# A change to a kernel

A Trainium2 kernel in Tile. Each change is traced through the code before it is run; then its result is given, and at the end why.

## The inputs

From the reference program:

~~~python
D_MODEL = 1024
BATCH = 1
SEQ = 512
DEPTH = 1
D_MIX = 2 * D_MODEL
D_CONV = D_MIX // 2
D_LRU = D_MIX - D_CONV
CONV_GROUPS = 8
LRU_HEADS = 8
LRU_HEAD_DIM = D_LRU // LRU_HEADS
CONV_KERNEL = 31
SHORT_CONV = 4
LRU_C = 8.0
D_IN = 3 * D_CONV + 2 * D_LRU
EPS = 1e-6
N_META = 16
GRID_W = 64
Q_BLOCK = 128
ROPE_THETA = 10000.0
MLA_HEADS = 4
Q_LORA = 256
KV_LORA = 128
NOPE_DIM = 128
ROPE_DIM = 64
V_DIM = 128
QK_DIM = NOPE_DIM + ROPE_DIM
GQA_HEADS = 4
GQA_KV_HEADS = 2
GQA_DIM = 128
AXIAL_HALF = GQA_DIM // 2
MLA_WIDTH = MLA_HEADS * V_DIM
GQA_WIDTH = GQA_HEADS * GQA_DIM
MIX_WIDTH = MLA_WIDTH + GQA_WIDTH
IN_SPLITS = (Q_LORA, KV_LORA, ROPE_DIM, GQA_HEADS * GQA_DIM, GQA_KV_HEADS * GQA_DIM, GQA_KV_HEADS * GQA_DIM)
IN_COLS = sum(IN_SPLITS)
IN_OFFSETS = tuple(int(o) for o in np.cumsum(IN_SPLITS)[:-1])
N_EXPERTS = 32
TOP_K = 4
D_FF = D_MODEL
SWIGLU_LIMIT = 7.0
SWIGLU_ALPHA = 1.702
RMS_EPS = 1e-6
LN_EPS = 1e-5
DEEPNORM_ALPHA = (2.0 * DEPTH) ** 0.25
def setup_inputs(seed=0):
    out = dict(first_inputs(seed))
    for name, value in second_inputs(seed + 1).items():
        if name != "x":
            out[name + "_2"] = value
    return out
def setup_inputs(seed=0):
    import zlib
    import numpy as np
    out = dict(_drawn_inputs(seed))
    spreads = {}
    factors = {'dw_b': 4.444,
     'cln_b': 6.888,
     'pw2_b': 3.803,
     'br': 8.0,
     'bi': 4.67,
     'g_q_a_2': 4.67,
     'g_q_gqa_2': 5.606,
     'g_k_gqa_2': 5.089,
     'b_router_2': 3.538,
     'b_gate_up_2': 8.0,
     'b_down_2': 6.41,
     'ln2_b_2': 2.853}
    for name, (base, spread) in spreads.items():
        noise = np.random.default_rng([zlib.crc32(name.encode()), seed]).standard_normal(out[name].shape)
        drawn = base * np.exp(spread * noise) if base else spread * noise
        out[name] = __import__('jax').numpy.asarray(drawn.astype(out[name].dtype))
    for name, factor in factors.items():
        out[name] = (out[name] * factor).astype(out[name].dtype)
    return out
~~~

## The kernel

This version passes the check below. Parts that the changes do not touch are left out, as marked.

~~~python
from contextlib import ExitStack
import numpy as np
import concourse.bass as bass
import concourse.tile as tile
from concourse import mybir
from concourse._compat import with_exitstack
F32 = mybir.dt.float32
F32R = mybir.dt.float32r
BF16 = mybir.dt.bfloat16
I32 = mybir.dt.int32
AF = mybir.ActivationFunctionType
OP = mybir.AluOpType
PSUM = bass.MemoryType.PSUM
DRAM = bass.MemoryType.DRAM
D = 1024
S = 512
NM = 16
NK = S + NM
HK = NK // 2
# ... lines 20 to 29 left out
def _tables():
    f = np.float32
    inv = (f(10000.0) ** (-np.arange(0, 64, 2, dtype=f) / f(64))).astype(f)
    pos = np.concatenate([np.arange(NM, NK), np.arange(NM)]).astype(f)
# ... lines 34 to 47 left out
    sq = np.zeros((128, 5, 128), f)
    sq[:, 0] = np.eye(128, dtype=f)
    sq[p, 1, swap] = 1.0
    sq[:, 2] = (p[:, None] < p[None, :])
    sq[:, 3] = p[None, :] + f(BIG)
    sq[:, 4, 0] = p
    sq[:, 4, 1:33] = np.arange(32)[None, :]
    sq[:, 4, 33:65] = (p[:, None] % 32 == np.arange(32)[None, :])
    sq[:, 4, 65] = p % 32
    return {"t_rope": np.ascontiguousarray(rope.astype(f)), "t_sq": sq}
class Weights:
    def __init__(self, nc, pools, slots):
        self.nc, self.slots = nc, list(slots)
        self.parts = [(pools, f"wpart{i}") for i in range(2)]
        self.todo, self.raw, self.part = [], [], []
    def add(self, *loads, split=True, n=2048):
        self.todo.append((loads, split, n))
    def issue(self):
        if not self.todo:
            return
        loads, split, n = self.todo.pop(0)
        pool, tag = slot = self.slots.pop(0)
        t = pool.tile([128, 2048], F32, tag=tag, name="wraw", bufs=1)
        for view, src in loads:
            self.nc.sync.dma_start(out=view(t), in_=src)
        self.raw.append((t, split, n, slot))
# ... lines 74 to 76 left out
    def split(self):
        t, s, n, slot = self.raw.pop(0)
        if not s:
            self.part.append((t, slot))
            return
        self.slots.append(slot)
        pool, tag = slot = self.parts.pop(0)
        self.parts.append(slot)
        hi = pool.tile([128, 2048], F32R, tag=tag + "h", name="whi", bufs=1)
        lo = pool.tile([128, 2048], F32R, tag=tag + "l", name="wlo", bufs=1)
        self.nc.scalar.copy(out=hi[:, :n], in_=t[:, :n])
        self.nc.vector.tensor_tensor(out=lo[:, :n], in0=t[:, :n], in1=hi[:, :n].bitcast(F32), op=OP.subtract)
        self.part.append((hi, lo))
        self.issue()
    def release(self, slot):
        self.slots.append(slot)
        self.issue()
    def ahead(self, n):
        while len(self.part) < n and self.raw:
            self.split()
    def get(self, ahead=1):
        self.ahead(1 + ahead)
        return self.part.pop(0)
@with_exitstack
def block_kernel(ctx, tc, A, out, dbg=None, upto=99):
# ... lines 102 to 110 left out
    wp = ctx.enter_context(tc.tile_pool(name="wp", bufs=3))
    msch = ctx.enter_context(ExitStack())
    msch.enter_context(tc.manual_schedule())
    def psa(name="pa", shape=(128, 512)):
        return ps.tile(list(shape), F32, tag="a", name=name, bufs=4)
    def pss(name="pss"):
        return ps.tile([128, 2, 512], F32, tag="s", name=name, bufs=2)
# ... lines 118 to 122 left out
    def split(pl, src, shape, tag, bufs=None, hi_engine=None):
        hi = pl.tile(shape, F32R, tag=tag + "h", name=tag + "h", bufs=bufs)
        lo = pl.tile(shape, F32R, tag=tag + "l", name=tag + "l", bufs=bufs)
        split_to(hi, lo, src)
        return hi, lo
    def split_to(hi, lo, src):
        act.copy(out=hi, in_=src)
        dve.tensor_tensor(out=lo, in0=src, in1=hi.bitcast(F32), op=OP.subtract)
    def bcast(v, pl, tag, bufs=None):
# ... lines 132 to 135 left out
    W = Weights(nc, wp, [(wp, f"wraw{i}") for i in range(RAW)])
# ... lines 137 to 145 left out
    for c in range(8):
        W.add(*[(lambda t, q_=q_: k8(t)[:, :, 128 * q_:128 * q_ + 128],
                 w_in[:, 1024 * q_ + 128 * c:1024 * q_ + 128 * c + 128].rearrange("(k p) n -> p k n", p=128))
                for q_ in range(2)])
    def add_gates(i):
        W.add(*[(lambda t, q_=q_: t[:, 256 * q_:256 * q_ + 256].rearrange("p (h e) -> p h e", h=2),
                 A[w][0, 2 * i:2 * i + 2].rearrange("h p e -> p h e")) for q_, w in enumerate(("wr", "wi"))], split=False)
# ... lines 153 to 156 left out
    for i in range(4):
        add_cols(w_in, 4096 + 256 * i)
        W.add((kn(2, 1024), mod_w[256 * i:256 * i + 256, 2048:3072].rearrange("(k p) n -> p k n", p=128)), split=False)
# ... lines 160 to 177 left out
    for hf in range(2):
        for g in (1, 0):
            W.add((kn(4, 512), w_o[512 * g:512 * g + 512, 512 * hf:512 * hf + 512]
                   .rearrange("(k p) n -> p k n", p=128)))
    b_gu, b_dn = A["b_gate_up_2"][0], A["b_down_2"][0]
    for src, n in ((b_gu, 2 * D), (b_dn, D)):
        W.add(*[(lambda t, q_=q_, n=n: t[32 * q_:32 * q_ + 32, 0:n], src) for q_ in range(2)], split=False)
    w_gu, w_dn = A["w_gate_up_2"][0], A["w_down_2"][0]
    NI = NE + NXS
    G, DN = [(0, q_) for q_ in range(4)] + [(1, q_) for q_ in range(4)], [(2, q_) for q_ in range(4)]
# ... lines 188 to 190 left out
    def add_pass(n, of):
        for e, g, q_ in passes(n):
            gu, dn = of(e)
            w = dn if g == 2 else gu[:, 1024 * g:1024 * g + 1024]
            W.add((kn(2, 1024), w[256 * q_:256 * q_ + 256, :].rearrange("(k p) n -> p k n", p=128)))
# ... lines 196 to 198 left out
    pB = st.enter_context(tc.tile_pool(name="pB", bufs=1))
# ... lines 200 to 215 left out
    ident = sq5[:, 0, :]
    def row_load(i, r0, src):
        pool.dma_start(out=R[r0:r0 + src.shape[0], i, :], in_=src)
# ... lines 219 to 241 left out
    act.activation(out=ss[:, 4:8], in_=ss[:, 0:4], func=AF.Sqrt, scale=1.0 / D, bias=eps[:, 0:1])
    dve.reciprocal(out=ss[:, 8:12], in_=ss[:, 4:8])
    C = const.tile([128, 4, 128], F32, name="C")
    def columns(i):
        pt = psa("ptr")
        pe.transpose(pt[:, 0:128], R[:, i, :], ident)
        act.copy(out=C[:, i, :], in_=pt[:, 0:128])
# ... lines 249 to 252 left out
    g_q_a, g_kv_a, g_q_g, g_k_g = col(8, 2, 3), col(10, 1, 3), col(11, 1, 3), col(12, 1, 3)
# ... lines 254 to 257 left out
    V = const.tile([128, 12, 8], F32, name="V")
    ca, sA, sB, cvec, ncvec = V[:, 0], V[:, 1], V[:, 2], V[:, 3], V[:, 4]
    ptc = psa("ptc")
    pe.transpose(ptc[:, 0:8], Rc, ident[0:8, 0:8])
# ... lines 262 to 273 left out
    for k in range(8):
        pt = psa("ptx")
        for i in range(4):
            pe.transpose(pt[:, 128 * i:128 * i + 128], xt[i][:, 128 * k:128 * k + 128], ident)
        act.copy(out=nT[:, k, :], in_=pt)
# ... lines 279 to 281 left out
    pm = psa("pm")
    for hf in range(2):
        mod_add(7, 1024 * hf, 1024 * hf + 1024)
        for m in range(8 * hf, 8 * hf + 8):
# ... lines 286 to 289 left out
    hh = pB.tile([128, 8, S], F32R, tag="hh", name="hh")
    hl = pB.tile([128, 8, S], F32R, tag="hl", name="hl")
    for k in range(8):
        if k % 2:
            act.activation(out=nT[:, k, :], in_=nT[:, k, :], func=AF.Identity, scale=sA[:, k:k + 1], bias=sB[:, k:k + 1])
# ... lines 295 to 297 left out
        split_to(hh[:, k, :], hl[:, k, :], nT[:, k, :])
        if k == 2:
            W.ahead(1)
    for k in range(8):
        dump(f"hT{k}", nT[:, k, :])
    pX.close()
    stY = ExitStack()
    pY = stY.enter_context(tc.tile_pool(name="pY", bufs=1, side="right"))
    pA = stA.enter_context(tc.tile_pool(name="pA", bufs=1))
    z, t_, q, po, tm = V[:, 5], V[:, 6], V[:, 7], V[:, 8], V[:, 9]
    dve.tensor_scalar(out=tm, in0=lam, scalar1=-1.0, scalar2=None, op0=OP.mult)
    dve.tensor_tensor(out=z, in0=lam, in1=tm, op=OP.min)
    act.activation(out=z, in_=z, func=AF.Exp)
    dve.tensor_scalar(out=po, in0=z, scalar1=2.0, scalar2=None, op0=OP.add)
    dve.reciprocal(out=po, in_=po)
    dve.tensor_tensor(out=t_, in0=z, in1=po, op=OP.mult)
    dve.tensor_tensor(out=q, in0=t_, in1=t_, op=OP.mult)
    dve.tensor_scalar(out=po, in0=q, scalar1=1.0 / 17, scalar2=1.0 / 15, op0=OP.mult, op1=OP.add)
    for n in (13, 11, 9, 7, 5, 3, 1):
        dve.tensor_tensor(out=po, in0=po, in1=q, op=OP.mult)
        dve.tensor_scalar(out=po, in0=po, scalar1=1.0 / n, scalar2=None, op0=OP.add)
    dve.tensor_tensor(out=po, in0=po, in1=t_, op=OP.mult)
    dve.tensor_scalar(out=tm, in0=tm, scalar1=0.0, scalar2=None, op0=OP.max)
    dve.scalar_tensor_tensor(out=tm, in0=po, scalar=2.0, in1=tm, op0=OP.mult, op1=OP.add)
    dve.tensor_scalar(out=cvec, in0=tm, scalar1=-LRU_C, scalar2=None, op0=OP.mult)
    dve.tensor_scalar(out=ncvec, in0=tm, scalar1=LRU_C, scalar2=None, op0=OP.mult)
    bg = []
    def drain(n):
        for _ in range(min(n, len(bg))):
            bg.pop(0)()
    def proj(o, w, m, xs, nk, n):
        (wh, wl) = w
        wv = [t[:, :nk * n].rearrange("p (k n) -> p k n", k=nk) for t in (wh, wl)]
        for k in range(nk):
            mm3(o, [t[:, k, 128 * m:128 * m + 128] for t in wv], [t[:, k, :] for t in xs], k == 0, k == nk - 1)
    acc = pY.tile([128, 8, NK], F32, tag="acc", name="acc")[:, :, 0:S]
# ... lines 334 to 339 stand in the diff
        return ylru[:, c, :]
    VV = 13
    def vv(name):
        return pA.tile([128, S + 32], F32, tag="vv", name=name, bufs=VV)
    vt = {}
    def conv31(c):
        v, st_ = vt[c], {}
        def start():
            st_["o"] = acc[:, c, :] if c in POOL_CONV else pss("pc")[:, 0, :]
            act.activation(out=st_["o"], in_=v[:, 30:30 + S], func=AF.Identity, scale=dw_col(30, c),
# ... lines 350 to 356 stand in the diff
            dve.scalar_tensor_tensor(out=acc[:, c, :] if j == 29 else st_["o"], in0=v[:, j:j + S], scalar=dw_col(j, c),
                                     in1=st_["o"], op0=OP.mult, op1=OP.add)
        if c in POOL_CONV:
            start()
            for j in range(30):
                tap(j)
        else:
            bg.append(start)
            bg.extend((lambda j=j: tap(j)) for j in range(30))
    for c in range(8):
        w = W.get(1)
        pcv, pcg = psa("pcv"), psa("pcg")
        proj(pcv, w, 0, (hh, hl), 8, 256)
        proj(pcg, w, 1, (hh, hl), 8, 256)
        sg = pA.tile([128, S], F32, tag="sg", name="sg", bufs=2)
        act.activation(out=sg, in_=pcg, func=AF.Sigmoid)
        drain(DR_V)
        v = vt[c] = vv("v")
        dve.memset(v[:, 0:30], 0.0)
        dve.tensor_tensor(out=v[:, 30:30 + S], in0=pcv, in1=sg, op=OP.mult)
        conv31(c)
    for c in range(8):
        dump(f"v{c}", vt[c][:, 30:30 + S])
    xs_, xsp, ixs = {}, {}, {}
    lxb = pA.tile([128, 2, S + 4], F32, tag="lx", name="lx")
    def lru_in(p):
        wx = W.get(1)
        for m in range(2):
            c = 2 * p + m
            plx = psa("plx")
# ... lines 387 to 393 stand in the diff
            for j in range(3):
# ... lines 395 to 401 stand in the diff
        g = pB.tile([128, 2, 512], F32R, tag="hm", name="gw")
        split_to(g[:, 0, :], g[:, 1, :], t[:, 0:512])
        W.release(slot)
        W.ahead(1)
        gw.append((g[:, 0, :], g[:, 1, :]))
    def lru_gates(p):
        wri = gw.pop(0)
        for c in (2 * p, 2 * p + 1):
            pr, pi = psa("pr"), psa("pi")
            mm3(pr, [t[:, 128 * (c % 2):128 * (c % 2) + 128] for t in wri], xsp[c], True, True)
            mm3(pi, [t[:, 256 + 128 * (c % 2):384 + 128 * (c % 2)] for t in wri], xsp[c], True, True)
            ix = ixs[c] = vv("ixs")[:, 0:S]
            act.activation(out=r8[:, c, :], in_=pr, func=AF.Sigmoid, bias=br[:, c:c + 1])
            act.activation(out=ix, in_=pi, func=AF.Sigmoid, bias=bi[:, c:c + 1])
            drain(DR_G)
            dve.tensor_tensor(out=ix, in0=ix, in1=xs_[c], op=OP.mult)
    t2 = {}
    def lru_a(cs):
        for c in cs:
            t2[c] = vv("t2")[:, 0:S]
            act.activation(out=t2[c], in_=r8[:, c, :], func=AF.Tanh, scale=ncvec[:, c:c + 1])
            act.activation(out=r8[:, c, :], in_=r8[:, c, :], func=AF.Exp, scale=cvec[:, c:c + 1])
            sqa = pA.tile([128, S], F32, tag="sg", name="sqa", bufs=2)
            act.activation(out=sqa, in_=r8[:, c, :], func=AF.Square)
            dve.scalar_tensor_tensor(out=t2[c], in0=sqa, scalar=1.0, in1=t2[c], op0=OP.add, op1=OP.mult)
    def lru_b(cs):
        for c in cs:
            act.activation(out=t2[c], in_=t2[c], func=AF.Sqrt)
        for c in cs:
            dve.tensor_tensor(out=ixs[c], in0=ixs[c], in1=t2[c], op=OP.mult)
            dve.tensor_tensor_scan(out=t2[c], data0=r8[:, c, :], data1=ixs[c], initial=0.0, op0=OP.mult, op1=OP.add)
# ... lines 433 to 435 left out
    def gate_acc(i):
        wg, slot = W.get(0)
# ... lines 438 to 443 left out
        W.release(slot)
        W.ahead(1)
    def silu_proj(dst, i, mid=None, beside=None):
        w = W.get(1)
        for m in range(2):
# ... lines 449 to 451 left out
            p_ = psa("pcs")
            proj(p_, w, m, (hh, hl), 8, 256)
# ... lines 454 to 461 left out
    gacc = pA.tile([128, 2, S + 4], F32, tag="lx", name="gacc").rearrange("p a b -> p (a b)")[:, 0:D]
# ... lines 463 to 470 left out
    pmu = pss("pmu")[:, 0, :]
# ... lines 472 to 479 left out
    W.ahead(3)
    pst_ = pss("pvar")[:, 0, :]
# ... lines 482 to 488 left out
    act.activation(out=cst[:, 1, :], in_=cst[:, 0, :], func=AF.Sqrt, scale=1.0 / D, bias=eps[:, 0:1])
# ... lines 490 to 492 left out
    prs = pss("prs")[:, 0, :]
    def normal(c):
        dve.tensor_tensor(out=acc[:, c, :], in0=acc[:, c, :], in1=prs, op=OP.mult)
        act.activation(out=acc[:, c, :], in_=acc[:, c, :], func=AF.Silu, scale=ncg[:, c:c + 1], bias=cln_b[:, c:c + 1])
    def chs(c):
        split_to(ch[:, c, :], cl[:, c, :], acc[:, c, :])
    def spread(m):
        if m == 0:
            for i in range(4):
                pe.matmul(prs[:, 128 * i:128 * i + 128], cst[:, 1, i:i + 1].to_broadcast([128, 128]), ident,
# ... lines 503 to 506 left out
    ch = pB.tile([128, 8, S], F32R, tag="hh", name="ch")
    cl = pB.tile([128, 8, S], F32R, tag="hl", name="cl")
# ... lines 509 to 515 left out
    yc = pY.tile([128, 8, NK], F32, tag="acc", name="yc")[:, :, 0:S]
    def yparts(u):
        ys = []
        for n in (2 * u, 2 * u + 1):
            src = yc[:, n, :] if n < 8 else ylru[:, n - 8, :]
            ys.append([pA.tile([128, S + 32], F32R, tag="vv", name="yb", bufs=VV)[:, 0:S] for _ in range(2)])
            split_to(*ys[-1], src)
        return ys
    for i in range(4):
        w = W.get(1)
        pps = [psa("pp"), psa("pp")]
        wv = [t.rearrange("p (k n) -> p k n", k=8) for t in w]
        for k in range(8):
            for m in range(2):
                mm3(pps[m], [t[:, k, 128 * m:128 * m + 128] for t in wv], [t[:, k, :] for t in (ch, cl)], k == 0, k == 7)
# ... lines 531 to 538 left out
            lru_y(range(4, 8))
    ys = yparts(0)
    for c in range(8):
        dump(f"yc{c}", yc[:, c, :])
        dump(f"ylru{c}", ylru[:, c, :])
    vec = pA.tile([128, 4, D], F32, tag="r8", name="vec")
    gb, fin, leg, leb = [vec[:, i, :] for i in range(4)]
    for t, v in ((gb, A["mod_b"][0, 2048:3072]), (fin, A["final_g"]), (leg, A["ln_emb_g_2"]), (leb, A["ln_emb_b_2"])):
        pool.dma_start(out=t, in_=bass.AP(tensor=v.tensor, offset=v.offset, ap=[[0, 128], [1, D]]))
    for hf in range(2):
        pg = pss("pg")[:, 0, :]
        pe.matmul(pg, ones, gacc[:, 512 * hf:512 * hf + 512], start=True, stop=True)
        dve.scalar_tensor_tensor(out=gb[:, 512 * hf:512 * hf + 512], in0=pg, scalar=1.0,
                                 in1=gb[:, 512 * hf:512 * hf + 512], op0=OP.add, op1=OP.add)
    pO = pA
    x2 = pB.tile([128, 4, D], F32, tag="hl", name="x2")
    pool.dma_start(out=x2, in_=x_in.rearrange("(i p) d -> p i d", p=128))
    def ln_stats(pl, src, n, dst, e):
        bs = pl.tile([128, 2, 6], F32, tag="bs", name="bs", bufs=2)
        for q_ in range(2):
            dve.bn_stats(out=bs[:n, q_, :], in_=src[:, 512 * q_:512 * q_ + 512])
        mv = pl.tile([128, 2], F32, tag="mv", name="mv", bufs=2)
        dve.bn_aggr(out=mv[:n], in_=bs[:n])
        act.activation(out=dst[:, 0:1], in_=mv[:n, 1:2], func=AF.Sqrt, bias=eps[:n, e:e + 1])
        dve.reciprocal(out=dst[:, 0:1], in_=dst[:, 0:1])
        dve.scalar_tensor_tensor(out=dst[:, 1:2], in0=mv[:n, 0:1], scalar=-1.0, in1=dst[:, 0:1],
                                 op0=OP.mult, op1=OP.mult)
    def affine(t, n, g, b):
        dve.tensor_tensor(out=t, in0=t, in1=g[:n], op=OP.mult)
        dve.tensor_tensor(out=t, in0=t, in1=b[:n], op=OP.add)
    hm = pB.tile([NM, D], F32, tag="hm", name="hm")
# ... lines 570 to 585 stand in the diff
        ys[u + 1] = yparts(u + 1)
        if u == 4:
            ys[6] = yparts(6)
        for i in range(4):
            out_mm(u, w, ys[u], i)
        if u == 2:
# ... lines 592 to 599 stand in the diff
    hT = [pY.tile([128, 8, NK], F32R, tag=t, name=n) for t, n in (("acc", "hTh"), ("ylru", "hTl"))]
    def emb(i):
        hi_, t = h[:, i, :], ss[:, 16 + 8 * i:24 + 8 * i]
# ... lines 603 to 616 stand in the diff
        act.activation(out=t[:, 5:6], in_=t[:, 5:6], func=AF.Sqrt, bias=eps[:, 1:2])
# ... lines 618 to 643 stand in the diff
    split_to(hT[0][:, :, S:], hT[1][:, :, S:], pt[:, 0:128].rearrange("p (k n) -> p k n", k=8))
    stA.close()
    st1 = ExitStack()
    p1 = st1.enter_context(tc.tile_pool(name="p1", bufs=1))
    pG = st1.enter_context(tc.tile_pool(name="pG", bufs=1))
    scr = pB.tile([128, 8, S], F32, tag="hl", name="scr").rearrange("p a b -> p (a b)")
# ... lines 650 to 663 stand in the diff
        free.extend(ts)
    permr = const.tile([128, 128], F32R, name="permr")
    act.copy(out=permr, in_=sq5[:, 1, :])
    def wide(p):
        return p[:, :, 0:HK]
    def w2(t):
        return t.rearrange("p (a n) -> p a n", a=2)
    def zproj(w, n, cols, meta):
# ... lines 672 to 682 stand in the diff
        return o
    def cslice(c0):
        return lambda t: t[:, c0:c0 + 128]
    stat = const.tile([128, 2, 40], F32, name="stat")
    pool.memset(stat, 1.0)
    sums = psa("sums")
    def colsum(c0, sq, ntile):
        for i in range(ntile):
            m = 128 if i < 4 else NM
            pe.matmul(sums[0:m, 8 * i + c0:8 * i + c0 + 1], sq[:, 128 * i:128 * i + m], ones[:, 0:1],
                      start=True, stop=True)
    def swapped(parts, n):
        if n == S:
            o = psa("psw")
            pe.matmul(o, permr, parts[0], start=True, stop=False)
            pe.matmul(o, permr, parts[1], start=False, stop=True)
            return o
        o = pss("psw")
        for q_ in range(2):
            sl_ = slice(HK * q_, HK * q_ + HK)
            pe.matmul(o[:, q_, 0:HK], permr, parts[0][:, sl_], start=True, stop=False)
            pe.matmul(o[:, q_, 0:HK], permr, parts[1][:, sl_], start=False, stop=True)
        return wide(o)
    def shp(ap, n):
        return ap[:, 0:S] if n == S else w2(ap[:, 0:NK])
    def cosines(zc, n, tab):
        pool.tensor_tensor(out=zc[:, 0:n], in0=zc[:, 0:n], in1=rope[:, 2 * tab, 0:n], op=OP.mult)
    def rotate(zc, parts, n, tab):
        sw = swapped(parts, n)
        t1 = take()
        dve.tensor_tensor(out=shp(t1, n), in0=sw, in1=shp(rope[:, 2 * tab + 1, :], n), op=OP.mult)
        dve.tensor_tensor(out=zc[:, 0:n], in0=zc[:, 0:n], in1=t1[:, 0:n], op=OP.add)
        give(t1)
    def normed(zc, c0):
        o = pss("pbc")
        for i in range(5):
            m = 128 if i < 4 else NM
            f0 = 128 * i
            while f0 < 128 * i + m:
                f1 = min(128 * i + m, HK if f0 < HK else NK)
                q_ = f0 // HK
                pe.matmul(o[:, q_, f0 - HK * q_:f1 - HK * q_],
                          stat[0:m, 1, 8 * i + c0:8 * i + c0 + 1].to_broadcast([m, 128]),
                          ident[0:m, f0 - 128 * i:f1 - 128 * i], start=True, stop=True)
                f0 = f1
        dve.tensor_tensor(out=w2(zc[:, 0:NK]), in0=w2(zc[:, 0:NK]), in1=wide(o), op=OP.mult)
    def stat_rsqrt(c0):
        for lo_, hi_, m in ((0, 4, 128), (4, 5, NM)):
            src, d0, d1 = [t.rearrange("p (i c) -> p i c", c=8)[:, :, c0:c0 + 1] for t in
                           (sums[0:m, 8 * lo_:8 * hi_], stat[0:m, 0, 8 * lo_:8 * hi_], stat[0:m, 1, 8 * lo_:8 * hi_])]
            act.activation(out=d0, in_=src, func=AF.Sqrt, bias=eps[0:m, 0:1])
            dve.reciprocal(out=d1, in_=d0)
    def taken(src, n, gain, scale):
        t = take()
        act.activation(out=shp(t, n), in_=src, func=AF.Copy, scale=gain)
        if scale is None:
            return t
        sq = take()
        act.activation(out=shp(sq, n), in_=src, func=AF.Square, scale=scale)
        return t, sq
    R128 = 128.0 ** -0.5
    QC = 64
    kgp, qgp, qa, kr, kvn, wz = [None] * 2, [None] * 4, [None] * 2, [None], [None], [None]
    def unit(m):
        if m == 0:
            wz[0] = W.get(1)
        return wz[0]
    vg = [pG.tile([128, 5, 256], F32R, tag=t, name=t) for t in ("vgh", "vgl")]
# ... lines 751 to 763 stand in the diff
        colsum(1 + g, sq, 5)
        give(sq)
        stat_rsqrt(1 + g)
        rotate(t, kp, NK, 1)
        yield
        normed(t, 1 + g)
# ... lines 770 to 776 stand in the diff
        stat_rsqrt(0)
        yield
        normed(t, 0)
# ... lines 780 to 786 stand in the diff
        rotate(t, kr[0], NK, 0)
        split_to(kr[0][0], kr[0][1], t)
        give(t)
    def g_qa(m):
        t, sq = taken(zproj(unit(m), 256, cslice(128 * m), False), S, g_q_a[:, m:m + 1], 1.0 / 16)
        qa[m] = split(p1, t[:, 0:S], [128, S], f"qa{m}")
        give(t)
        yield
        colsum(QC + m, sq, 4)
        give(sq)
    def g_qg(hd):
        t, sq = taken(zproj(unit(hd % 2), 256, cslice(128 * (hd % 2)), False), S, g_q_g, R128)
        qp = qgp[hd] = split(pG, t[:, 0:S], [128, S], f"qg{hd}")
        cosines(t, S, 1)
        yield
        colsum(QC + 2 + hd, sq, 4)
        give(sq)
        rotate(t, qp, S, 1)
        split_to(qp[0], qp[1], t[:, 0:S])
        give(t)
    def staggered(gens):
        live = []
        while gens or live:
            if gens:
                live.insert(0, gens.pop(0))
            live = [g for g in live if next(g, live) is not live]
    qr, qn_, kn_, vm = [None] * 2, [None] * 4, [None] * 4, [None] * 2
    def g_qr(pair):
        pq = psa("pqr")
        for k in range(2):
            mm3(pq, [t[:, k, 512 + 128 * pair:640 + 128 * pair] for t in wqv], qa[k], k == 0, k == 1)
        t = taken(pq, S, 1.0, None)
        qp = qr[pair] = split(p1, t[:, 0:S], [128, S], f"qr{pair}")
        cosines(t, S, 0)
        yield
        rotate(t, qp, S, 0)
        split_to(qp[0], qp[1], t[:, 0:S])
        give(t)
    def latent_values(pair, ks=range(5)):
# ... lines 826 to 828 left out
        for i in ks:
            m = 128 if i < 4 else NM
            pv = psa("pvm")
# ... lines 832 to 834 left out
            split_to(vm[pair][0][0:m, i, :], vm[pair][1][0:m, i, :], o_)
    def latent_head(hd):
        pq = psa("pqn")
        for k in range(2):
            mm3(pq, [t[:, k, 128 * hd:128 * hd + 128] for t in wqv], qa[k], k == 0, k == 1)
        qn_[hd] = split(pG, pq, [128, S], f"qg{hd}")
        pk = pss("pkn")
        for q_ in range(2):
            mm3(pk[:, q_, 0:HK], [t[:, 256 * hd:256 * hd + 128] for t in wkv],
                [t[:, HK * q_:HK * q_ + HK] for t in kvn[0]], True, True)
        kn_[hd] = [pG.tile([128, NK], F32R, tag=f"kgp{hd % 2}{t}", name="kn") for t in "hl"]
        act.copy(out=w2(kn_[hd][0]), in_=wide(pk))
        dve.tensor_tensor(out=w2(kn_[hd][1]), in0=wide(pk), in1=w2(kn_[hd][0]).bitcast(F32), op=OP.subtract)
    P = {}
    def scores(hd, i):
        if hd >= 4:
            parts, sc = [(qgp[hd - 4], kgp[(hd - 4) // 2], 0, 128)], hd - 2
        else:
            b0 = 64 * (hd % 2)
            parts, sc = [(qn_[hd], kn_[hd], 0, 128), (qr[hd // 2], kr[0], b0, b0 + 64)], 1
        s_ = pss("psc")
        for q_ in range(2):
            kk = slice(HK * q_, HK * q_ + HK)
            for n, (qp, kp, p0_, p1_) in enumerate(parts):
                mm3(s_[:, q_, 0:HK], [t[p0_:p1_, 128 * i:128 * i + 128] for t in qp],
                    [t[p0_:p1_, kk] for t in kp], n == 0, n == len(parts) - 1)
        mx = const.tile([128, 4], F32, tag="mx", name="mx", bufs=4)
        pp = p1.tile([128, NK], F32, tag="P", name="P", bufs=8)
        dve.tensor_reduce(out=mx[:, 0:1], in_=wide(s_), axis=mybir.AxisListType.XY, op=OP.max)
        dve.tensor_scalar(out=mx[:, 1:2], in0=mx[:, 0:1], scalar1=qsn[:, i, sc:sc + 1], scalar2=None, op0=OP.mult)
        act.activation(out=w2(pp), in_=wide(s_), func=AF.Exp, scale=qst[:, i, sc:sc + 1], bias=mx[:, 1:2],
# ... lines 866 to 873 left out
    def probs_T(hd, kt):
        m = 128 if kt < 4 else NM
        pt = psa("ptp")
        for i in range(4):
            pe.transpose(pt[0:m, 128 * i:128 * i + 128], P[hd, i][:, 128 * kt:128 * kt + m], ident)
        hi, lo = PT[kt] = [pPs[0].tile([128, S], F32R, tag=t, name=t, bufs=3)[0:m] for t in ("PTh", "PTl")]
        act.copy(out=hi, in_=pt[0:m])
        return lambda: dve.tensor_tensor(out=lo, in0=pt[0:m], in1=hi.bitcast(F32), op=OP.subtract)
    o2 = pB.tile([128, 2, S], F32, tag="hm", name="o2")
    po_ = {}
    def values(hd, kt):
        m = 128 if kt < 4 else NM
        v, c0 = (vg, 128 * ((hd - 4) // 2)) if hd >= 4 else (vm[hd // 2], 128 * (hd % 2))
        if kt == 0:
            po_[hd] = psa("pov")
        mm3(po_[hd], [t[0:m, kt, c0:c0 + 128] for t in v], PT.pop(kt), kt == 0, kt == 4)
    osp = []
    def weighed(hd):
        g = hd // 4
        if not osp:
            osp.extend(pB.tile([128, 8, S], F32R, tag=t, name=n) for t, n in (("hl", "osh"), ("hh", "osl")))
        act.activation(out=osp[0][:, hd, :], in_=po_[hd], func=AF.Copy, scale=g_o[:, hd:hd + 1])
        dve.scalar_tensor_tensor(out=osp[1][:, hd, :], in0=po_[hd], scalar=g_o[:, hd:hd + 1],
                                 in1=osp[0][:, hd, :].bitcast(F32), op0=OP.mult, op1=OP.subtract)
        sq = o2[:, g, :] if hd % 4 == 0 else pPs[0].tile([128, S], F32, tag="osq", name="osq", bufs=2)
        act.activation(out=sq, in_=po_[hd], func=AF.Square, scale=512.0 ** -0.5)
        if hd % 4:
            pool.tensor_tensor(out=o2[:, g, :], in0=o2[:, g, :], in1=sq, op=OP.add)
    qst = const.tile([128, 4, 8], F32, name="qst")
    qsn = const.tile([128, 4, 8], F32, name="qsn")
    def g_scales():
        act.copy(out=qst[:, :, 0:6], in_=sums[:, QC:QC + 32].rearrange("p (i c) -> p i c", c=8)[:, :, 0:6])
        dve.tensor_tensor(out=qst[:, :, 1:2], in0=qst[:, :, 0:1], in1=qst[:, :, 1:2], op=OP.add)
        act.activation(out=qst[:, :, 1:6], in_=qst[:, :, 1:6], func=AF.Sqrt, bias=eps[:, 0:1])
        dve.reciprocal(out=qst[:, :, 1:6], in_=qst[:, :, 1:6])
        dve.tensor_scalar(out=qst[:, :, 1:2], in0=qst[:, :, 1:2], scalar1=192.0 ** -0.5, scalar2=None, op0=OP.mult)
        dve.tensor_scalar(out=qst[:, :, 2:6], in0=qst[:, :, 2:6], scalar1=R128, scalar2=None, op0=OP.mult)
        dve.tensor_scalar(out=qsn[:, :, 1:6], in0=qst[:, :, 1:6], scalar1=-1.0, scalar2=None, op0=OP.mult)
        yield
    def g_scores(i):
        scores(heads[0], i)
        yield
        divide()
    wqv, wkv, qrs, pPs = [], [], [g_qr(0), g_qr(1)], []
    def g_first(pair):
        if pair == 0:
            wqv.extend(t[:, 0:1536].rearrange("p (k n) -> p k n", k=2) for t in W.get(1))
            wkv.extend(t[:, 0:1024] for t in W.get(0))
            stY.close()
            pPs.append(st1.enter_context(tc.tile_pool(name="pP", bufs=1, side="right")))
        next(qrs[pair])
        yield
    def g_values(ks):
# ... lines 927 to 933 stand in the diff
    beside = {2: [(latent_head, 0)], 3: [(latent_head, 1)], 4: [(latent_head, 2)],
              5: [(latent_head, 3), (latent_values, 1)]}
    for s_, hd in enumerate(heads):
        for kt in range(5):
            if s_ == 7 and late:
                divide()
            rest = probs_T(hd, kt)
            if kt < 4 and s_ < 7:
                scores(heads[s_ + 1], kt)
            if len(late) > (kt < 4):
                divide()
            rest()
            if s_ == 0 and kt in (1, 2):
                next(qrs[kt - 1], None)
            if kt == 0 and s_:
                values(heads[s_ - 1], 4)
            if kt == 1 and s_:
                weighed(heads[s_ - 1])
            if kt:
                values(hd, kt - 1)
        for f, *a in beside.get(s_, []):
            f(*a)
        if s_ > 5:
            W.ahead(s_ - 5)
    values(heads[7], 4)
    weighed(heads[7])
    rst = const.tile([128, 4, 2], F32, name="rst")
    def o_scales():
        pso = psa("pso")
        for g in range(2):
# ... lines 964 to 966 left out
        act.activation(out=rst, in_=pso[:, 0:8].rearrange("p (i g) -> p i g", i=4), func=AF.Sqrt, bias=eps[:, 0:1])
# ... lines 968 to 983 left out
    W.parts.insert(0, (pK, "wpart2"))
    bgu = pK.tile([64, 2 * D], F32R, tag="bgu", name="bgu")
    bdn = pK.tile([64, D], F32R, tag="bdn", name="bdn")
    def biases(dst, n):
        bt, slot = W.get(0)
# ... lines 989 to 996 left out
        W.release(slot)
# ... lines 998 to 1010 left out
    def norm1(i):
        hi_ = hr[:, i, :]
        st_ = ss[:, 40 + 2 * i:42 + 2 * i]
        ln_stats(pC, hi_, 128, st_, 1)
        act.activation(out=hi_, in_=hi_, func=AF.Identity, scale=st_[:, 0:1], bias=st_[:, 1:2])
        affine(hi_, 128, l1g, l1b)
        pool.dma_start(out=h1_d[128 * i:128 * i + 128, :], in_=hi_)
    def logits(i):
        hi_ = hr[:, i, :]
        pt = pss("pth1")
        for k in range(8):
            pe.transpose(pt[:, k // 4, 128 * (k % 4):128 * (k % 4) + 128], hi_[:, 128 * k:128 * k + 128], ident)
        hT1 = pC.tile([128, 8, 128], F32, tag="hT1", name="hT1", bufs=2)
        act.copy(out=hT1, in_=pt.rearrange("p a (k n) -> p (a k) n", k=4))
        pl_ = psa("plog")
# ... lines 1026 to 1028 left out
        h2 = pB.tile([128, D], F32, tag="hm", name="h2")
        act.activation(out=h2, in_=hi_, func=AF.Copy, scale=ALPHA)
        pool.dma_start(out=acc_d[128 * i:128 * i + 128, :], in_=h2)
    for hf in range(2):
        sl_ = slice(512 * hf, 512 * hf + 512)
        wb = [t.rearrange("p (k n) -> p k n", k=4) for t in W.get(1)]
        wa = [t.rearrange("p (k n) -> p k n", k=4) for t in W.get(1)]
        for i in range(4):
            pa, pb = psa("pwa"), psa("pwb")
# ... lines 1038 to 1040 left out
            if hf == 0 and i == 0:
                o_scales()
            t1 = pC.tile([128, 512], F32, tag="t1", name="t1", bufs=3)
            act.activation(out=t1, in_=pa, func=AF.Copy, scale=rst[:, i, 0:1])
            dve.scalar_tensor_tensor(out=t1, in0=pb, scalar=rst[:, i, 1:2], in1=t1, op0=OP.mult, op1=OP.add)
            dve.scalar_tensor_tensor(out=hr[:, i, sl_], in0=hr[:, i, sl_], scalar=ALPHA, in1=t1, op0=OP.mult, op1=OP.add)
            if hf:
# ... lines 1048 to 1067 left out
    pp_ = psa("ppos")
# ... lines 1069 to 1073 left out
    for i in range(4):
        act.activation(out=ex[:, i, :], in_=lg[:, i, 0:NE], func=AF.Exp, bias=nmx[:, i:i + 1])
# ... lines 1076 to 1093 left out
    def rows_at(oh, cols):
        pi_ = psa("pidx")
# ... lines 1096 to 1170 left out
    def transposed(xg, a):
        pt = psa("pxt")
        for k in range(4):
            pe.transpose(pt[:, 128 * k:128 * k + 128], xg[:, 512 * a + 128 * k:512 * a + 128 * k + 128], ident)
        return slice(4 * a, 4 * a + 4), pt.rearrange("p (k n) -> p k n", k=4)
    def swiglu(pg, ac):
# ... lines 1177 to 1179 left out
        act.activation(out=sg, in_=v2[:, :, :, 0], func=AF.Sigmoid, scale=1.702)
# ... lines 1181 to 1187 left out
    def act_T(ac, c):
        pt = psa("pat")
        for j in range(2):
            pe.transpose(pt[:, 128 * j:128 * j + 128], ac[:, 256 * c + 128 * j:256 * c + 128 * j + 128], ident)
        return slice(2 * c, 2 * c + 2), pt[:, 0:256].rearrange("p (k n) -> p k n", k=2)
    def into(parts, k, src):
        split_to(*[t[:, k, :] for t in parts], src)
    W.slots += [(pM, f"wraw{RAW + i}") for i in range(RAWX)]
    W.parts.append((pM, "wpart3"))
# ... lines 1197 to 1223 left out
    def xpose(n):
        it = its[n]
        it["pt"] = [transposed(it["xg"], a) for a in range(2)]
    def xparts(n):
        it = its[n]
        it["xp"] = [pM.tile([128, 8, 128], F32R, tag=t, name=t, bufs=2) for t in ("xTh", "xTl")]
        for pt in it["pt"]:
            into(it["xp"], *pt)
# ... lines 1232 to 1235 left out
            it["at"] = [pM.tile([128, 8, 128], F32R, tag=t, name=t) for t in ("ath", "atl")]
# ... lines 1237 to 1242 left out
    def finish(n):
        it = its.pop(n)
        y = pM.tile([128, D], F32, tag="y", name="y")
        act.activation(out=y.rearrange("p (a n) -> p a n", a=2), in_=it["acc"][2], func=AF.Copy, scale=it["gt"])
# ... lines 1247 to 1255 left out
    before = {0: [], 1: [(at_parts, -1, 2), (at_parts, -1, 3)], 2: [(place, 2)], 4: [(finish, -1), (gather, 2)],
              5: [(xparts, 1)], 6: [(glu, 0, 0)], 9: [(at_parts, 0, 0), (at_parts, 0, 1)], 10: [(glu, 0, 1)]}
# ... lines 1258 to 1268 left out
    for n in range(NI + 1):
# ... lines 1270 to 1280 left out
        for p, (e, g, q_) in zip(where, passes(n)):
            run(before.get(p, []), n)
            it = its[e]
            wh, wl = [t.rearrange("p (k n) -> p k n", k=2) for t in W.get(AHEAD - 1)]
            if q_ == 0:
                bias = bgu[:, 1024 * g:1024 * g + 1024] if g < 2 else bdn
                acc = pss("pg")
                it.setdefault("acc", {})[g] = acc
                for c in range(2):
                    pe.matmul(acc[:, c, :], it["se"], bias[:, 512 * c:512 * c + 512], start=True, stop=False)
            acc, src = it["acc"][g], it["xp"] if g < 2 else it["at"]
            for k in range(2):
                sh, sl_ = [t[:, 2 * q_ + k, :] for t in src]
                last = q_ == 3 and k == 1
# ... lines 1295 to 1297 left out
                if k == 0:
                    run(midst.get(p, []), n)
            W.ahead(AHEAD)
# ... lines 1301 to 1303 left out
    with tc.For_i(NXS, total, 1) as it:
        with tc.manual_schedule():
# ... lines 1306 to 1328 left out
            for g, (w, bias, src) in enumerate(((gu[:, 0:D], bguf[:, 0:D], xT), (gu[:, D:], bguf[:, D:], xT),
                                                (dn, bdnf, aT))):
                p_ = pss("pg")
                for c in range(2):
                    pe.matmul(p_[:, c, :], se, bias[:, 512 * c:512 * c + 512], start=True, stop=False)
                for q_ in range(4):
# ... lines 1335 to 1337 left out
                    sp.dma_start(out=t, in_=w[256 * q_:256 * q_ + 256, :].rearrange("(k p) n -> p k n", p=128))
                    for k in range(2):
                        for c in range(2):
                            pe.matmul(p_[:, c, :], src[:, 2 * q_ + k, :], t[:, k, 512 * c:512 * c + 512],
                                      start=False, stop=(q_ == 3 and k == 1))
# ... lines 1343 to 1347 left out
                else:
                    act.activation(out=y.rearrange("p (a n) -> p a n", a=2), in_=p_, func=AF.Copy, scale=gt)
# ... lines 1350 to 1358 left out
    for i in range(4):
        st_ = ss[:, 48 + 2 * i:50 + 2 * i]
        ln_stats(pF, hf_[i], 128, st_, 1)
        act.activation(out=hf_[i], in_=hf_[i], func=AF.Identity, scale=st_[:, 0:1], bias=st_[:, 1:2])
# ... lines 1363 to 1386 left out
~~~

## The check

Each version is built for the chip and then run in the instruction-level simulator with its race detector on. The run must end, and the outputs must be finite and agree with the reference within bounds. A version can fail by a data race, a semaphore race, a deadlock, NaN or inf, wrong values, a read of memory that it has not written, or a refusal by the build. The simulator fills memory that was never written with NaN and refuses most reads of bytes that still belong to an earlier tile. Tile gives a tile its slot at its first write; tiles of one tag take their slots in the order in which the code first writes them, while other ready work may be reordered; a deadlock over slots is found when the kernel is built. The race detector takes semaphore waits and drains, with what follows from them, as order. Queue order serves between TensorE's matmuls and transposes, except in the row-tile case below; on another engine it does not order a compute instruction's write after an earlier compute instruction's read, whatever the distance. It also counts as data races, when nothing orders them, two engines on one PSUM bank and 32-partition quadrant, reads included; two matmuls from different row tiles of one tiling mode into one bank and quadrant; and two Pool instructions in which different Q7 cores both read or both write the same 16 partitions, the cores being counted from each operand's start partition. A wait on an engine's compute instruction covers its earlier compute instructions. Most reads of SBUF or PSUM bytes last written under another tensor's name are refused, padding included.

## Change 1, to the kernel above

~~~diff
--- before.py
+++ after.py
@@ -334,6 +334,7 @@
     scs = [pA.tile([128, 4, S], F32, tag=t, name=t) for t in ("scsh", "scsl")]
     r8 = pA.tile([128, 8, S], F32, tag="r8", name="r8")
     ylru = pY.tile([128, 8, NK], F32, tag="ylru", name="ylru")[:, :, 0:S]
+    spare = [pA.tile([128, 4 * S], F32R, tag=t, name=t) for t in ("spareh", "sparel")]
     def scs_(c):
         return scs[c // 4][:, c % 4, :]
     def ylru_(c):
@@ -350,7 +351,7 @@
                            bias=dw_b[:, c:c + 1])
         def tap(j):
             if c in POOL_CONV:
-                pr_ = pA.tile([128, S], F32, tag="prod", name="prod", bufs=2)
+                pr_ = spare[1][:, S * (2 + j % 2):S * (3 + j % 2)].bitcast(F32)
                 pool.tensor_scalar(out=pr_, in0=v[:, j:j + S], scalar1=dw_col(j, c), scalar2=0.0, op0=OP.mult, op1=OP.add)
                 pool.tensor_tensor(out=st_["o"], in0=st_["o"], in1=pr_, op=OP.add)
                 return
@@ -387,7 +388,7 @@
             proj(plx, wx, m, (hh, hl), 8, 256)
             lx = lxb[:, m, 0:S + 3]
             dve.memset(lx[:, 0:3], 0.0)
-            xs = pA.tile([128, S], F32, tag="xs", name="xs", bufs=2)
+            xs = spare[1][:, S * (c % 2):S * (c % 2 + 1)].bitcast(F32)
             act.copy(out=lx[:, 3:], in_=plx)
             act.activation(out=xs, in_=plx, func=AF.Identity, scale=sc_w[:, 24 + c:25 + c], bias=sc_b[:, c:c + 1])
             drain(DR_LX)
@@ -395,7 +396,8 @@
                 dve.scalar_tensor_tensor(out=xs, in0=lx[:, j:j + S], scalar=sc_w[:, 8 * j + c:8 * j + c + 1], in1=xs,
                                          op0=OP.mult, op1=OP.add)
             xs_[c] = xs
-            xsp[c] = split(pA, xs, [128, S], "xsp", bufs=2)
+            xsp[c] = [spare[0][:, S * (2 * (c % 2) + n):S * (2 * (c % 2) + n + 1)] for n in range(2)]
+            split_to(*xsp[c], xs)
     gw = []
     def gate_weights():
         t, slot = W.get(0)
@@ -570,16 +572,17 @@
     pool.dma_start(out=hm, in_=A["meta_tokens_2"])
     acc8 = [psa("po0"), psa("po1"), psa("po2"), psa("po3")]
     s2 = [pss("po4"), pss("po5")]
-    po = [s2[0], s2[1], acc8[0:2], acc8[2:4]]
+    po = [acc8[0:2], acc8[2:4], s2[0], s2[1]]
     def po_(i, hf):
-        return po[i][:, hf, :] if i < 2 else po[i][hf]
+        return po[i][hf] if i < 2 else po[i][:, hf, :]
     def out_mm(u, w, ys, i):
         for kk in range(2):
             for hf in range(2):
                 mm3(po_(i, hf), [t[:, 128 * i:128 * i + 128] for t in ys[kk]],
                     [t[:, 1024 * kk + 512 * hf:1024 * kk + 512 * hf + 512] for t in w], u == 0 and kk == 0,
                     u == 7 and kk == 1)
-    W.parts.insert(0, (pA, "scs"))
+    extra = [(pA, "scs"), (pA, "spare")]
+    W.parts[0:0] = extra
     ys = {0: ys}
     for u in range(5):
         w = W.get(1)
@@ -592,8 +595,9 @@
             ln_stats(pO, hm, NM, ss[0:NM, 16:18], 1)
             dve.tensor_scalar(out=hm, in0=hm, scalar1=ss[0:NM, 16:17], scalar2=ss[0:NM, 17:18], op0=OP.mult, op1=OP.add)
             affine(hm, NM, leg, leb)
-    w5, w6, w7 = W.get(2), W.get(1), W.get(0)
-    W.parts.remove((pA, "scs"))
+    w5, w6, w7, wvg = W.get(3), W.get(2), W.get(1), W.get(0)
+    for slot in extra:
+        W.parts.remove(slot)
     ys[7] = yparts(7)
     h = pB.tile([128, 4, D], F32, tag="hh", name="h")
     h_d = dram.tile([S, D], F32, name="h_d")
@@ -603,14 +607,15 @@
         for hf in range(2):
             sl_ = slice(512 * hf, 512 * hf + 512)
             dve.tensor_tensor(out=h[:, i, sl_], in0=po_(i, hf), in1=gb[:, sl_], op=OP.mult)
-        dve.tensor_tensor(out=hi_, in0=hi_, in1=x2[:, i, :], op=OP.add)
+        x_ = x2[:, i, :]
+        dve.tensor_tensor(out=hi_, in0=hi_, in1=x_, op=OP.add)
         junk = pA.tile([128, D], F32, tag="lx", name="junk2")
         act.activation(out=junk, in_=hi_, func=AF.Square, accum_out=t[:, 0:1])
         act.activation(out=t[:, 1:2], in_=t[:, 0:1], func=AF.Sqrt, scale=1.0 / D, bias=eps[:, 0:1])
-        dve.tensor_tensor(out=hi_, in0=hi_, in1=fin, op=OP.mult)
+        dve.tensor_tensor(out=x_, in0=hi_, in1=fin, op=OP.mult)
         bs = pA.tile([128, 2, 6], F32, tag="bs", name="bs", bufs=2)
         for q_ in range(2):
-            dve.bn_stats(out=bs[:, q_, :], in_=hi_[:, 512 * q_:512 * q_ + 512])
+            dve.bn_stats(out=bs[:, q_, :], in_=x_[:, 512 * q_:512 * q_ + 512])
         dve.reciprocal(out=t[:, 2:3], in_=t[:, 1:2])
         dve.bn_aggr(out=t[:, 3:5], in_=bs)
         dve.tensor_scalar(out=t[:, 5:6], in0=t[:, 4:5], scalar1=t[:, 2:3], scalar2=t[:, 2:3], op0=OP.mult, op1=OP.mult)
@@ -618,26 +623,24 @@
         dve.reciprocal(out=t[:, 5:6], in_=t[:, 5:6])
         dve.tensor_tensor(out=t[:, 6:7], in0=t[:, 5:6], in1=t[:, 2:3], op=OP.mult)
         dve.scalar_tensor_tensor(out=t[:, 7:8], in0=t[:, 3:4], scalar=-1.0, in1=t[:, 6:7], op0=OP.mult, op1=OP.mult)
-        act.activation(out=hi_, in_=hi_, func=AF.Identity, scale=t[:, 6:7], bias=t[:, 7:8])
+        act.activation(out=hi_, in_=x_, func=AF.Identity, scale=t[:, 6:7], bias=t[:, 7:8])
         eng = dve if i == 3 else pool
         eng.tensor_tensor(out=hi_, in0=hi_, in1=leg, op=OP.mult)
         eng.tensor_tensor(out=hi_, in0=hi_, in1=leb, op=OP.add)
         pool.dma_start(out=h_d[128 * i:128 * i + 128, :], in_=hi_)
         dump(f"h_{i}", hi_)
     def h_T(i):
-        pt = pss("pth")
-        for k in range(8):
-            pe.transpose(pt[:, k // 4, 128 * (k % 4):128 * (k % 4) + 128], h[:, i, 128 * k:128 * k + 128], ident)
-        src = pt.rearrange("p a (k n) -> p (a k) n", k=4)
-        split_to(hT[0][:, :, 128 * i:128 * i + 128], hT[1][:, :, 128 * i:128 * i + 128], src)
+        for a in range(2):
+            pt = psa("pth")
+            for k in range(4):
+                pe.transpose(pt[:, 128 * k:128 * k + 128], h[:, i, 512 * a + 128 * k:512 * a + 128 * k + 128], ident)
+            split_to(*[t[:, 4 * a:4 * a + 4, 128 * i:128 * i + 128] for t in hT], pt.rearrange("p (k n) -> p k n", k=4))
     for i in range(4):
         for u, w in ((5, w5), (6, w6), (7, w7)):
             out_mm(u, w, ys[u], i)
-        if i == 3:
-            W.ahead(1)
         emb(i)
-        if i in (1, 2):
-            h_T(i - 1)
+        if i > 1:
+            h_T(i - 2)
     pt = psa("pthm")
     for k in range(8):
         pe.transpose(pt[:, 16 * k:16 * k + 16], hm[:, 128 * k:128 * k + 128], ident[0:NM, 0:NM])
@@ -650,14 +653,6 @@
     rope = scr[:, 0:4 * NK].rearrange("p (t n) -> p t n", t=4)
     pool.dma_start(out=rope, in_=A["t_rope"])
     free = [scr[:, NK * n:NK * n + NK] for n in range(4, 7)]
-    def h_last():
-        h_T(2)
-        yield
-    def h_very_last():
-        h_T(3)
-        scr2 = pB.tile([128, 8, S], F32, tag="hh", name="scr2").rearrange("p a b -> p (a b)")
-        free.extend(scr2[:, NK * n:NK * n + NK] for n in range(7))
-        yield
     def take():
         return free.pop(0)
     def give(*ts):
@@ -672,11 +667,11 @@
         wv = [t[:, :8 * n].rearrange("p (k n) -> p k n", k=8) for t in w]
         if meta:
             o = pss("pz")
-            for q_ in range(2):
+            def half(q_):
                 for k in range(8):
                     mm3(o[:, q_, 0:HK], [cols(t[:, k, :]) for t in wv],
                         [t[:, k, HK * q_:HK * q_ + HK] for t in hT], k == 0, k == 7)
-            return wide(o)
+            return wide(o), half
         o = psa("pz")
         for k in range(8):
             mm3(o, [cols(t[:, k, :]) for t in wv], [t[:, k, 0:S] for t in hT], k == 0, k == 7)
@@ -751,13 +746,16 @@
     def g_vg(i):
         m = 128 if i < 4 else NM
         pv = psa("pvg")
-        wv = [t.rearrange("p (k n) -> p k n", k=8) for t in unit(i)]
+        wv = [t.rearrange("p (k n) -> p k n", k=8) for t in wvg]
         for k in range(8):
             mm3(pv[0:m, 0:256], [t[:, k, 128 * i:128 * i + m] for t in hT], [t[:, k, :] for t in wv], k == 0, k == 7)
         split_to(vg[0][0:m, i, :], vg[1][0:m, i, :], pv[0:m, 0:256])
         yield
     def g_kg(g):
-        t, sq = taken(zproj(unit(g), 256, cslice(128 * g), True), NK, g_k_g, R128)
+        o, half = zproj(unit(g), 256, cslice(128 * g), True)
+        half(0)
+        half(1)
+        t, sq = taken(o, NK, g_k_g, R128)
         kp = kgp[g] = split(pG, t, [128, NK], f"kgp{g}")
         cosines(t, NK, 1)
         yield
@@ -770,7 +768,11 @@
         split_to(kp[0], kp[1], t)
         give(t)
     def g_kv():
-        t, sq = taken(zproj(unit(0), 256, cslice(0), True), NK, g_kv_a, R128)
+        o, half = zproj(unit(0), 256, cslice(0), True)
+        half(0)
+        yield
+        half(1)
+        t, sq = taken(o, NK, g_kv_a, R128)
         yield
         colsum(0, sq, 5)
         give(sq)
@@ -780,7 +782,11 @@
         kvn[0] = split(p1, t, [128, NK], "kvn")
         give(t)
     def g_kpe():
-        t = taken(zproj(unit(1), 256, cslice(128), True), NK, 1.0, None)
+        o, half = zproj(unit(1), 256, cslice(128), True)
+        half(0)
+        yield
+        half(1)
+        t = taken(o, NK, 1.0, None)
         kr[0] = split(p1, t, [128, NK], "kr")
         cosines(t, NK, 0)
         yield
@@ -927,7 +933,17 @@
         latent_values(0, ks)
         yield
     heads = [4, 5, 6, 7, 0, 1, 2, 3]
-    staggered([g_vg(0), h_last(), g_vg(1), g_vg(2), h_very_last(), g_vg(4), g_vg(3)] + [g_kv(), g_kpe()] + [g_kg(g) for g in range(2)]
+    vgs, latent = [g_vg(i) for i in range(5)], [g_kv(), g_kpe()]
+    for g in vgs[0:2]:
+        next(g)
+    h_T(2)
+    next(vgs[2])
+    for g in latent:
+        next(g)
+    h_T(3)
+    scr2 = pB.tile([128, 8, S], F32, tag="hh", name="scr2").rearrange("p a b -> p (a b)")
+    free.extend(scr2[:, NK * n:NK * n + NK] for n in range(7))
+    staggered(latent + vgs[3:] + [g_kg(g) for g in range(2)]
               + [g_qg(hd) for hd in range(4)] + [g_qa(m) for m in range(2)]
               + [g_first(0), g_scales(), g_scores(0), g_first(1), g_scores(1), g_values((0, 1)),
                  g_scores(2), g_values((2, 3, 4)), g_scores(3)])
~~~

### Trace

1. The hunks, in order.
- 334: adds `spareh`/`sparel` in pA, each [128, 2048] F32R, 8 KiB per partition.
- 350: `prod` becomes columns 1024..2047 of `sparel`, alternating with j.
- 387 and 395: `xs` becomes columns 0..1023 of `sparel`, by c%2. The `xsp` pair becomes quarters of `spareh`.
- 570: the output-projection PSUM tiles swap, so i<2 uses the four "a" banks and i=2,3 the two "s" pairs. `W.parts` gains the slots scs and spare.
- 592: `wvg` is now taken together with w5..w7, and both extra slots are removed.
- 603, 618: `emb` works through `x2`. `h_T` uses two `psa` tiles instead of one `pss`. `W.ahead(1)` at i==3 goes, and `h_T` lags by two.
- 650..672: `h_last` and `h_very_last` go; `zproj` returns `half`.
- 751..780: `g_vg` reads `wvg`; `g_kg`, `g_kv` and `g_kpe` use `half`.
- 927: a hand-written start order replaces the first part of the staggered list.

2. Space in pA. Removed: `prod` 2 x 2 KiB, `xs` 2 x 2 KiB, and `xsph`/`xspl` at 2 x 2 KiB each, 16 KiB together. Added: 2 x 8 KiB = 16 KiB. The net is zero.

3. Do `xs` and `prod` overlap? c=0 gives columns 0..511 and c=1 gives 512..1023. j=0 gives 1024..1535, j=1 gives 1536..2047, and j=29 gives 1536..2047 again. They are disjoint. `xsp` for c%2=0 takes 0..511 and 512..1023, and for c%2=1 the upper 1024 columns. The reuse distance is two, as `bufs=2` gave. Each slice is written (`pool.tensor_scalar`, `act.activation`, `split_to`) before its first read, under the name of the spare tile. Both inputs of the Pool add are in SBUF, which is legal for GpSimd.

4. PSUM in the output projection. `po_(0,·)` and `po_(1,·)` are psa tiles, read by `emb(0)` and `emb(1)`. `h_T(0)` runs at i=2 after `emb(2)` and takes two psa slots, whose readers in `emb(0)` were issued earlier. At i=3 `h_T(1)` takes the slots of po2 and po3, read by `emb(1)`. Each new tile is first written after its predecessor's last reader in code order, so this closes. Each half of `h_T` writes 512 columns, one 2 KiB bank.

5. `emb` through `x2`. `x_ = hi_*fin` is written after the add has read x2[:, i, :]; `bn_stats` and the Identity then read `x_`. The Square reads `hi_` before the Identity overwrites it, and both are ScalarE work with a tracked dependency. The algebra is unchanged.

6. Which part slot does each weight get? Let w0 be the first w_o piece, and let Px be the part it sits in. `split` pops the front of `parts` and appends it at the back, so the list is [Py, Px] before the change point. After `W.parts[0:0] = extra` it is [scs, spare, Py, Px].
- u=0: `W.get(1)` splits w1 into scs. u=1: w2 into spare. u=2: w3 into Py. u=3: w4 into Px. u=4: w5 into scs, after w1 was used at u=1.
- `W.get(3)` calls `ahead(4)` with one part in hand: w6 into spare, w7 into Py, wvg into Px. Earlier holders w2, w3 and w4 were used at u=2, 3 and 4.
- `get(2)`, `get(1)` and `get(0)` split nothing more and leave `part` empty.
The list is then [scs, spare, Py, Px], and after the removals [Py, Px]. If a left-out line had split one piece more beforehand, Py and Px would swap names, but wvg would still hold the last entry of a two-entry list.

7. When is the next split? The old `W.ahead(1)` at i==3 is gone, and `g_vg` no longer calls `unit`. The first call is `g_kv`'s `unit(0)`, that is `W.get(1)`, which runs `ahead(2)` on an empty `part`. It therefore splits two pieces:
- the kv/kpe weight into Py, where w7 was; w7's readers, the `out_mm` calls, were all issued earlier;
- the kg weight into Px, where wvg lives.
`raw` is not empty at that point: every split appends its raw slot and issues the next load, and many loads remain queued. The kg piece is split, since `zproj` takes it as a hi/lo pair.

8. Is wvg finished by then? The new order is `next(vgs[0])`, `next(vgs[1])`, `h_T(2)`, `next(vgs[2])`, then `for g in latent: next(g)`. `vgs[3]` and `vgs[4]` come only in `staggered(latent + vgs[3:] + ...)`. Both read `wvg` through `wv = [... for t in wvg]`. So wvg has two readers after the point where `pool.tile(... tag=tag + "h", bufs=1)` is first written again.

9. Could the slot wait resolve at run time? The kernel runs under `tc.manual_schedule()`, in code order per engine. `self.nc.scalar.copy(out=hi...)` for kg needs wvg's slot, which is released after all of its accessors, the matmuls of `vgs[3]` and `vgs[4]` included. `vgs[3]` reads columns 384..511 of `hT`, which `h_T(3)` writes through `act.copy`, on ScalarE behind the blocked copy. ScalarE is strict FIFO, as the Trainium skill's page on PSUM says. Thus the copy waits for `vgs[3]`, `vgs[3]` for `h_T(3)`'s copy, and that copy for the blocked one. The cycle holds on every schedule that keeps this order.

10. Did the old code avoid this? There wvg was split at i==3 and kv at `g_vg(0)`. `g_kv`'s `W.get(1)` put kg into wvg's slot only after all five `g_vg` had issued their matmuls. The new early start of `g_kv` removes that property.

11. The remaining places. `g_kv` and `g_kpe` hold both pss slots across the yield. `h_T(3)` and `g_vg` use psa, so nothing takes a third pss before `taken` has read the first two. `half(0)` reads `hT` columns 0..263, and 256..263 come from `h_T(2)`, issued earlier. `take()` is called only after `half(1)`, when `free` has been extended by seven. `permr` and `rope` are untouched.

12. Weighing. The spare slices, the PSUM swap and the split halves all close. The reuse of wvg's part slot before `vgs[3]` and `vgs[4]` does not, and it is certain. The slot wait can never be met, so the expected failure is a deadlock over slots found when the kernel is built, before any value is computed.

Verdict before the run: it deadlocks (chance of passing: 4 in 100).

### Result

The version deadlocked.

~~~text
DeadlockException: Deadlock detected!
Tile whi_3244 (needed by I-3246, InstTensorCopy from kernel.py::87) is waiting for a slot of tag 'wpart0h' of pool 'wp' (bufs=1); all of that tag's slots are held by whi_2839.
Tile wraw_3248 (needed by I-3249, InstDMACopy from kernel.py::72) is waiting for a slot of tag 'wraw1' of pool 'wp' (bufs=1); all of that tag's slots are held by wraw_2843.
If the tiles on a line above must be live at the same time, raise bufs= for their tag or give some of them another tag.
  line 1399, in kernel: with tile.TileContext(nc) as tc:
~~~

## Trying a fix

Steps 7 to 9 found this fault. `whi_3244` is the kg piece's high part, and `whi_2839`, holding `wpart0h`, is wvg's. The `wraw_3248` line follows from it: that load likely wants the raw slot which the blocked split still has to read.

~~~diff
--- before.py
+++ after.py
@@ -769,5 +769,6 @@
         give(t)
     def g_kv():
-        o, half = zproj(unit(0), 256, cslice(0), True)
+        wz[0] = W.get(0)
+        o, half = zproj(wz[0], 256, cslice(0), True)
         half(0)
         yield
~~~

`W.get(0)` splits only the kv/kpe piece, into w7's slot. `g_kpe` still finds it in `wz[0]`. `g_kg(0)` then splits kg into wvg's slot after `vgs[3]` and `vgs[4]`, and the next piece into kv's slot after both second halves. No space is added, and the split halves still start before `h_T(3)`. The risk is a value or race fault that the build failure hid; the traced PSUM and scratch lifetimes make it small. Chance of passing: 87 in 100.

The patched version passed the check.

The run confirms that splitting one piece in `g_kv` removes the slot cycle, and that the values and the race detector hold; the patched version was not run on a chip. The patch cures the fault. It gives up having kg split ahead: `g_kg(0)` now splits two pieces itself. The order of the queued pieces and the reading of `wraw_3248` rest partly on left-out lines. No run tested the other hunks alone.

## Why change 1 failed

The deciding rule is that a `bufs=1` slot frees only after its holder's last access, so a split into that slot closes a cycle when a reader of the holder is queued behind the split, or waits for work that is. A split issued behind every reader of the holder avoids this. It comes from the message together with the code's order under `tc.manual_schedule()`. Before the change, `g_kv` stood after all five `g_vg` in the `staggered` list, which kept the prefetching `W.get(1)` behind the readers.

On a chip. The build stops while the instructions are being ordered, so no program exists and nothing reaches a chip.

The trace in hindsight. Steps 7 to 9 decided it, and they hold. One false label: step 6 says "the first w_o piece". The pieces read by `out_mm` are laid out as two blocks of 1024 columns, while the printed `w_o` loads use `kn(4, 512)` and are taken later as `wb` and `wa`. The slot rotation is unaffected. That the next two pieces are kv/kpe and kg rests on left-out `W.add` lines, though the use in `g_kv` and `g_kg` fits. The spare slices, PSUM swap and split halves also stand in the patched version, which passed.

To carry over. When a consumer is started earlier in a hand-ordered schedule, count how many pieces its prefetching `get` splits, name the tile in each slot it takes, and check that no reader of that tile waits for work queued behind the split. Issuing the split behind every such reader is the simple way to be sure.
